# Transformer block with differential attention, gated linear recurrence and spatial gating

A Trainium2 kernel in Tile, and a series of changes to it. Each change is traced through the code, then its result is given.

The kernel modulates 512 tokens and 256 context tokens, then runs a 32-step attention loop (8 heads of 4 query tiles), a recurrent branch over 8 channel groups, a spatial gating branch and an output projection. Most matmul operands are split into a high and a low part, and `mm3` sums three products in PSUM. Projection weights are requested ahead through `want`, converted into four rotating slots, and handed out strictly in request order by `w_next`. TensorE follows the order of the code, while the other engines are scheduled as their operands and tile slots become ready. PSUM holds two one-bank `acc` tiles and three two-bank `big` tiles, and a tile waits for the readers of the slot's earlier tile.

## The inputs

The reference program's inputs, by name, type and shape:

~~~text
x: float32 [1, 512, 1024]
c: float32 [1, 1024]
ctx: float32 [1, 256, 1024]
c_ctx: float32 [1024]
w_ada: float32 [1, 1024, 3072]
b_ada: float32 [1, 3072]
w_in: float32 [1, 1024, 12288]
b_in: float32 [1, 12288]
conv_w: float32 [1, 4, 1024]
conv_b: float32 [1, 1024]
lru_wa: float32 [1, 2, 8, 128, 128]
lru_ba: float32 [1, 2, 1024]
lru_wx: float32 [1, 2, 8, 128, 128]
lru_bx: float32 [1, 2, 1024]
lru_lambda: float32 [1, 2, 1024]
diff_lambda: float32 [1, 4, 64]
diff_norm_g: float32 [1, 128]
sgu_ln_g: float32 [1, 1024]
sgu_ln_b: float32 [1, 1024]
sgu_w: float32 [1, 8, 128, 128]
sgu_b: float32 [1, 8, 128]
w_branch: float32 [1, 3, 1024, 1024]
w_out: float32 [1, 1024, 1024]
ln_g: float32 [1, 1024]
ln_b: float32 [1, 1024]
~~~

## The kernel

This version passes the check below. Parts that the changes do not touch are left out, as marked.

~~~python
from contextlib import ExitStack
import numpy as np
import concourse.bass as bass
import concourse.tile as tile
from concourse import mybir
from concourse.masks import make_identity
from concourse._compat import with_exitstack
F32 = mybir.dt.float32
F32R = mybir.dt.float32r
AF = mybir.ActivationFunctionType
ALU = mybir.AluOpType
PSUM = bass.MemoryType.PSUM
P = 128
D = 1024
KT = 8
T = 512
TC = 256
TA = T + TC
H = 8
CW = 256
ALPHA = 2.0 ** 0.25
EPS = 1e-5
@with_exitstack
def block_kernel(ctx, tc, x, c, cctx_in, c_ctx, w_ada, b_ada, w_in, b_in, conv_w, conv_b,
# ... lines 25 to 28 left out
    V, S, G, PE = nc.vector, nc.scalar, nc.gpsimd, nc.tensor
    def f(ap):
        return ap.bitcast(F32)
    ctx.enter_context(tc.manual_schedule(engines={nc.tensor.engine}))
    cp = ctx.enter_context(tc.tile_pool(name="cp", bufs=1))
    gp = ctx.enter_context(tc.tile_pool(name="gp", bufs=1))
    wp = ctx.enter_context(tc.tile_pool(name="wp", bufs=2))
    acc = ctx.enter_context(tc.tile_pool(name="acc", bufs=2, space=PSUM))
    big = ctx.enter_context(tc.tile_pool(name="big", bufs=3, space=PSUM))
    def acc_t(name):
        return acc.tile([P, 512], F32, tag="acc", name=name)
    def big_t(name):
        return big.tile([P, 1024], F32, tag="big", name=name)
    def split(dst_h, dst_l, src):
        S.copy(dst_h, src)
        V.tensor_tensor(dst_l, src, f(dst_h), ALU.subtract)
    def mm3(ps, A, B, asl, bsl, first=True, last=True):
        n = len(asl)
        for i in range(n):
            ah, al = A[0][asl[i]], A[1][asl[i]]
            bh, bl = B[0][bsl[i]], B[1][bsl[i]]
            PE.matmul(ps, ah, bh, start=(first and i == 0), stop=False)
            PE.matmul(ps, ah, bl, start=False, stop=False)
            PE.matmul(ps, al, bh, start=False, stop=(last and i == n - 1))
    def proj_cm(ps, W, X, n0, n1, ks=range(KT)):
        mm3(ps, W, X, [np.s_[:, k, :] for k in ks], [np.s_[:, k, n0:n1] for k in ks],
            0 in ks, KT - 1 in ks)
    def proj_th(ps, X, tt, W, half):
        mm3(ps, X, W, [np.s_[:, 4 * half + k, tt * P:(tt + 1) * P] for k in range(4)],
            [np.s_[:, k, :] for k in range(4)], half == 0, half == 1)
    def proj_tm(ps, X, tt, W, ks=range(KT)):
        mm3(ps, X, W, [np.s_[:, k, tt * P:(tt + 1) * P] for k in ks],
            [np.s_[:, k, :] for k in ks], 0 in ks, KT - 1 in ks)
    reqs, pieces, raws, parts, last = [], [], {}, {}, {}
    state = {"dma": 0, "conv": 0, "use": 0, "lo": G, "keep": None, "slot": 0}
    def want(kind, src, c0, slots=None):
        i, n = len(reqs), 1 if kind == "cm" else 2
        if slots is None:
            slots = [(state["slot"] + j) % 4 for j in range(n)]
        state["slot"] = slots[-1] + 1
        reqs.append((kind, src, c0, slots, [last.get(sl) for sl in slots]))
        for sl in slots:
            last[sl] = i
        pieces.extend([(i, 0)] if kind == "cm" else [(i, 0), (i, 1)])
    def retired(i):
        return i is None or (i < state["use"] - 1 and i != state["keep"])
    def w_dma():
        if state["dma"] >= len(pieces):
# ... lines 77 to 79 left out
        if kind == "cm":
            raw = wp.tile([P, KT, P], F32, tag="raw", bufs=3, name=f"raw{i}")
            nc.sync.dma_start(raw, src[:, c0:c0 + P].rearrange("(k p) c -> p k c", p=P))
        elif kind != "tm":
            raw = wp.tile([P, 2, 512], F32, tag="raw", bufs=3, name=f"raw{i}_{part}")
# ... lines 85 to 87 left out
        else:
            raw = wp.tile([P, KT // 2, CW], F32, tag="raw", bufs=3, name=f"raw{i}_{part}")
# ... lines 90 to 93 left out
    def w_conv(ahead=True):
# ... lines 95 to 97 left out
        if kind == "cm":
            t = wp.tile([P, 2, KT, P], F32R, tag=f"w{slots[0]}", bufs=1, name=f"w{i}")
            parts[i] = (t[:, 0], t[:, 1])
            h, l = parts[i]
        else:
            if part == 0:
                dims = [P, KT, CW] if kind == "tm" else [P, 4, 512]
                parts[i] = tuple(wp.tile(dims, F32R, tag=f"w{sl}", bufs=1, name=f"w{i}{n}")
# ... lines 106 to 108 left out
        state["hi"] = S.copy(h, raws[j])
        state["lo"].tensor_tensor(l, raws[j], f(h), ALU.subtract)
        state["conv"] += 1
        if ahead:
            w_dma()
    def pump(n=1):
        for _ in range(n):
            if state["conv"] >= len(pieces):
                return
            i, part = pieces[state["conv"]]
            if part == 0 and not all(retired(x) for x in reqs[i][4]):
                return
            w_conv()
    def w_next():
        i = state["use"]
        state["use"] += 1
        while state["conv"] < len(pieces) and pieces[state["conv"]][0] <= i:
            w_conv()
        return parts[i]
    win = w_in[0]
    def want_k(h, slots=None):
        want("cm", win, 3 * D + h * P, slots)
    def want_q(h, slots=None):
        want("cm", win, 2 * D + h * P, slots)
    def want_v(p, slots=None):
        want("tm", win, 4 * D + p * CW, slots)
    def want_gb(h, slots=None):
        want("cm", win, 5 * D + h * P, slots)
    fill = {-1: ([("gb", 0, 0)], []), 0: ([("gb", 1, 0)], []), 1: ([("gb", 2, 0)], [])}
    for p in range(3):
# ... lines 139 to 151 left out
    for i in sorted(fill):
        for kind, j, n in fill[i][0] + fill[i][1]:
            if n == 0:
                plan.append((kind, j, i))
    for h in range(2):
        want_k(h)
# ... lines 158 to 160 left out
    for kind, i, _ in plan:
# ... lines 162 to 165 left out
        else:
            want_k(i, (next(turns),))
            want_q(i, (next(turns),))
    want("cm", win, 0)
    for i in range(9):
        if i < 7:
            want("cm", win, (i + 1) * P)
        if i > 1:
            want("cm", win, D + (i - 2) * P)
        if i == 0:
            want("cm", win, 10 * D)
        if i > 0:
            want("cm", w_branch[0, 1], (i - 1) * P)
        if 0 < i < 8:
            want("cm", win, 10 * D + i * P)
    want("cm", win, D + 7 * P)
    def want_th(src, c0):
        for n in range(2):
            want(f"t{n}", src, c0, (2 * n, 2 * n + 1))
    for j in range(2):
        want_th(win, 7 * D + j * 512)
    for g in range(8):
        want("cm", win, 9 * D + g * P)
        want("cm", w_branch[0, 0], g * P)
    for j in range(2):
        want_th(win, 6 * D + j * 512)
    for g in range(8):
        want("cm", win, 8 * D + g * P)
    for g in range(8):
        want("cm", win, 11 * D + g * P)
    for g in range(8):
        want("cm", w_branch[0, 2], g * P)
    want_th(w_out[0], 0)
    for j in range(2, 4):
        want("tm", w_out[0], j * CW)
    ident = cp.tile([P, P], F32, name="ident")
    make_identity(nc, ident)
    ones = cp.tile([P, P], F32, name="ones")
    V.memset(ones, 1.0 / P)
    epst = cp.tile([P, 1], F32, name="epst")
    V.memset(epst, EPS)
    tiny = cp.tile([P, 1], F32, name="tiny")
    V.memset(tiny, 2.0 ** -100)
    halfc = cp.tile([P, 1], F32, name="halfc")
    V.memset(halfc, 0.5)
    hb = cp.tile([P, 8], F32, name="hb")
    vbg = cp.tile([P, 8], F32, name="vbg")
    sc16 = cp.tile([P, 16], F32, name="sc16")
    colB = cp.tile([P, P], F32, name="colB")
    colC = cp.tile([P, P], F32, name="colC")
    gcol = cp.tile([P, 1], F32, name="gcol")
    nlam = cp.tile([P, 1], F32, name="nlam")
    lam1 = cp.tile([P, 1], F32, name="lam1")
    vbias = cp.tile([P, 8], F32, name="vbias")
    n8sp = cp.tile([P, 16], F32, name="n8sp")
    p8sp = cp.tile([P, 16], F32, name="p8sp")
    xh = gp.tile([P, 2, KT, T], F32R, tag="x", name="xhl")
    X = (xh[:, 0], xh[:, 1])
    chl = gp.tile([P, 2, KT, TC], F32R, tag="c", name="chl")
    C = (chl[:, 0], chl[:, 1])
    def bcol(t):
        return colC[:, t:t + 1]
    pre = {}
    with tc.tile_pool(name="hd", bufs=1) as hd:
        colA = hd.tile([P, P], F32, name="colA")
        mods = hd.tile([P, 4, KT], F32, name="mods")
        xtok = hd.tile([P, 4, D], F32, name="xtok")
        ctok = hd.tile([P, 2, D], F32, name="ctok")
        rowA = hd.tile([P, P], F32, name="rowA")
# ... lines 235 to 238 left out
        w32 = hd.tile([P, KT, 32], F32, name="w32")
        V.memset(w32, 0.0)
        rowB = hd.tile([P, P], F32, name="rowB")
        rowC = hd.tile([P, P], F32, name="rowC")
        V.memset(rowB, 0.0)
        V.memset(rowC, 0.0)
        dl = hd.tile([P, 4, 64], F32, name="dl")
        adaw = {}
        def load_ada(r):
            for c0 in (256 * r, 1024 + 256 * r):
                adaw[c0] = hd.tile([P, KT, 256], F32, tag="ada", bufs=6, name=f"ada{c0}")
            n = KT // 2 if r == 0 else KT
            for k0 in range(0, KT, n):
                for c0 in (256 * r, 1024 + 256 * r):
                    nc.sync.dma_start(adaw[c0][:, k0:k0 + n],
                                      w_ada[0][k0 * P:(k0 + n) * P, c0:c0 + 256]
                                      .rearrange("(k p) c -> p k c", p=P))
        def load_x(r):
            cs = slice(256 * r, 256 * r + 256)
            nc.sync.dma_start(xtok[:, :, cs], x[0].rearrange("(t p) d -> p t d", p=P)[:, :, cs])
        def load_c(r):
            cs = slice(256 * r, 256 * r + 256)
            nc.sync.dma_start(ctok[:, :, cs],
                              cctx_in[0].rearrange("(t p) d -> p t d", p=P)[:, :, cs])
# ... lines 263 to 272 left out
        load_ada(1)
        w_conv(False)
        load_c(1)
        load_x(2)
# ... lines 277 to 280 left out
        load_c(3)
        tb = big_t("tcolA")
        PE.transpose(tb[:, 0:P], rowA, ident)
        V.tensor_copy(colA, tb[:, 0:P])
        sg = hd.tile([P, 16], F32, name="sg16")
# ... lines 286 to 290 left out
        def ada_mm(r):
            ps = acc_t(f"ada{r}")
            for k in range(KT):
                for j in range(4):
                    c0 = 256 * r + (1024 if j >= 2 else 0)
                    PE.matmul(ps[32 * j:32 * j + 32, 0:P], w32[:, k, :],
                              adaw[c0][:, k, (j % 2) * P:(j % 2) * P + P],
                              start=(k == 0), stop=(k == KT - 1), tile_position=(0, 32 * j))
            sb = hd.tile([P, P], F32, tag="adas", bufs=2, name=f"adas{r}")
            V.tensor_copy(sb, ps[:, 0:P])
            adas[r] = sb
        def ada_cols(r):
            tp = acc_t(f"adat{r}")
            PE.transpose(tp[:, 0:P], adas[r], ident)
            tv = tp[:, 0:P].rearrange("p (t j i) -> p t j i", t=2, j=2)
            for i in range(2):
                for sc in range(2):
                    o = 16 + 8 * sc + 2 * r
                    V.scalar_tensor_tensor(mods[:, 2 * i + sc, 2 * r:2 * r + 2], tv[:, sc, :, i],
                                           float(sc), colA[:, o:o + 2], op0=ALU.add, op1=ALU.add)
        def to_cm(r, i):
            tok, n = ((xtok, T), (ctok, TC))[i]
            tps = [big_t(f"x{i}_0")] if r == 0 else [acc_t(f"x{i}_{r}{j}") for j in range(2 - i)]
            pss = []
            for j in range(2):
                k = 2 * r + j
                ps = tps[j][:, 0:n] if len(tps) == 2 else tps[0][:, j * n:j * n + n]
                for tt in range(n // P):
                    PE.transpose(ps[:, tt * P:(tt + 1) * P], tok[:, tt, k * P:(k + 1) * P], ident)
                pss.append(ps)
            return pss
        def modulate(r, i, pss):
            dst, n = ((xh, T), (chl, TC))[i]
            for j in range(2):
                k = 2 * r + j
                xm = hd.tile([P, n], F32, tag=f"xm{i}", bufs=2, name=f"xm{i}_{k}")
                V.tensor_scalar(xm, pss[j], mods[:, 2 * i + 1, k:k + 1], mods[:, 2 * i, k:k + 1],
                                op0=ALU.mult, op1=ALU.add)
                S.copy(dst[:, 0, k, :], xm)
                (V if i == 0 else G).tensor_tensor(dst[:, 1, k, :], xm, f(dst[:, 0, k, :]),
                                                   ALU.subtract)
        x0 = to_cm(0, 0)
        ada_mm(0)
# ... lines 334 to 352 left out
        def more(name, r):
            j, h = int(name[-1] == "1") * 2 + int(name[0] == "q"), int(name[-1])
            ks = range(2 * r, 2 * r + 2)
            if name[:2] == "kc":
                proj_cm(pre["kc", h], parts[j], C, 0, TC, ks)
            else:
                proj_cm(pre[name[0], h], parts[j], X, 0, T, ks)
# ... lines 360 to 393 left out
        pr = hd.tile([P, 2, 64], F32, name="pr")
        V.tensor_tensor(pr, dl[:, 0:4:2, :], dl[:, 1:4:2, :], ALU.mult)
        l2 = hd.tile([P, 2], F32, name="l2")
        V.tensor_reduce(l2, pr, mybir.AxisListType.X, ALU.add)
        e2 = hd.tile([P, 2], F32, name="e2")
# ... lines 399 to 406 left out
    sp16 = {n: cp.tile([P, 16], F32, name="sp" + n) for n in ("ab", "mx", "y", "z2")}
    def softplus():
        lam = colB[:, 72:88]
        ab, mx, y, z2 = (sp16[n] for n in ("ab", "mx", "y", "z2"))
        z, q = p8sp, n8sp
        ops = [lambda: V.tensor_scalar(ab, lam, -1.0, None, op0=ALU.mult),
               lambda: V.tensor_scalar(mx, ab, 0.0, None, op0=ALU.max),
               lambda: V.tensor_tensor(ab, ab, lam, ALU.max),
               lambda: S.activation(y, ab, AF.Exp, scale=-1.0),
               lambda: V.tensor_scalar(z, y, 2.0, None, op0=ALU.add),
               lambda: V.reciprocal(z, z),
               lambda: V.tensor_tensor(z, z, y, ALU.mult),
               lambda: V.tensor_tensor(z2, z, z, ALU.mult),
               lambda: V.memset(q, 2.0 / 19)]
        for n in range(17, 0, -2):
            ops.append(lambda: V.tensor_tensor(q, q, z2, ALU.mult))
            ops.append(lambda n=n: V.tensor_scalar(q, q, 2.0 / n, None, op0=ALU.add))
        ops += [lambda: V.tensor_tensor(q, q, z, ALU.mult),
                lambda: V.tensor_tensor(q, q, mx, ALU.add),
                lambda: V.tensor_scalar(p8sp, q, 8.0, None, op0=ALU.mult),
                lambda: V.tensor_scalar(n8sp, q, -8.0, None, op0=ALU.mult)]
        for fn in ops:
            chore(0.08, "softplus", fn)
    ob = gp.tile([P, H, T], F32, tag="h", name="ob")
    shmask = [(i + 16) % 32 for i in range(32)]
    mp = tc.alloc_tile_pool(name="mp", bufs=1, side="right", reuse_waits="tile")
    a1 = tc.alloc_tile_pool(name="a1", bufs=1, side="right", reuse_waits="tile")
    at = tc.alloc_tile_pool(name="at", bufs=1, reuse_waits="tile")
    msb = mp.tile([P, 2, T], F32, tag="msb", name="msb")
    ropc = a1.tile([P, T], F32, name="ropc")
    rops = a1.tile([P, T], F32, name="rops")
# ... lines 438 to 441 left out
    def chore(cost, tag, fn, after=-1):
        chores.append((cost, tag, fn, after))
    turn = [None, -1]
    def drain(budget):
        while chores and budget > 0:
            tags, held = [], []
            for _, t, _, after in chores:
                if after > turn[1]:
                    held.append(t)
                elif t not in tags and t not in held:
                    tags.append(t)
            if not tags:
                return
            tag = tags[1] if len(tags) > 1 and turn[0] == tags[0] else tags[0]
            j = next(j for j, ch in enumerate(chores) if ch[1] == tag)
            cost, turn[0], fn, _ = chores.pop(j)
            budget -= cost
            fn()
    def drain_tag(tag):
        while any(ch[1] == tag for ch in chores):
            drain(0.01)
    zq = []
    def z_evac(ps, b, name):
        if name in ("k1", "q1"):
            z = ob[:, 6 + (name == "q1"), :]
            S.activation(z, ps, AF.Identity, bias=b)
            return z
        if len(zq) >= 2:
            drain_tag(zq.pop(0))
        z = a1.tile([P, T], F32, tag="z", bufs=2, name="z" + name)
        S.activation(z, ps, AF.Identity, bias=b)
        zq.append(name)
        return z
    def rope(z, name):
        t = {}
        def c0():
            t[0] = a1.tile([P, T], F32, tag="t1", bufs=2, name="t1" + name)
            V.stream_shuffle(t[0], z, shmask)
            V.tensor_tensor(z, z, ropc, ALU.mult)
        chore(1.3, name, c0)
        chore(0.6, name, lambda: V.tensor_tensor(t[0], t[0], rops, ALU.mult))
        chore(0.6, name, lambda: V.tensor_tensor(z, z, t[0], ALU.add),
              -1 if turn[1] < 0 else turn[1] + 1)
    def q_evac(h, ps):
# ... lines 486 to 488 left out
        def hi():
            qds[h] = at.tile([P, 2, T], F32R, tag="qd", bufs=2, name="qd" + n)
            S.mul(qds[h][:, 0, :], z, 0.125)
        def lo():
            qd = qds[h]
            V.scalar_tensor_tensor(qd[:, 1, :], z, 0.125, f(qd[:, 0, :]),
                                   op0=ALU.mult, op1=ALU.subtract)
        chore(0.1, n, hi, 4 * h - 5)
        chore(0.7, n, lo)
    def k_split(n, h, z, sl):
        def hi():
            if h not in kds:
                kds[h] = at.tile([P, 2, TA], F32R, tag="kd", bufs=2, name=f"kd{h}")
            S.copy(kds[h][:, 0, sl], z)
        def lo():
            kd = kds[h]
            V.tensor_tensor(kd[:, 1, sl], z, f(kd[:, 0, sl]), ALU.subtract)
        w = (sl.stop - sl.start) / 960
        chore(0.1, n, hi, 4 * h - 5)
        chore(w + 0.15, n, lo)
    def k_evac(h, ps):
        n = f"k{h}"
        z = z_evac(ps, bcol(24 + h), n)
        rope(z, n)
        k_split(n, h, z, slice(0, T))
    def kc_evac(h, ps):
        drain_tag(f"c{h - 1}")
        zc = a1.tile([P, TC], F32, tag="zc", bufs=1, name=f"zc{h}")
        S.activation(zc, ps, AF.Identity, bias=bcol(24 + h))
        k_split(f"c{h}", h, zc, slice(T, TA))
    def v_alloc(p, hs=(0, 1)):
        for h in (2 * p + i for i in hs):
            vhl[h] = (at.tile([P, 6, P], F32R, tag="vh", bufs=3, name=f"vh{h}"),
                      at.tile([P, 6, P], F32R, tag="vl", bufs=3, name=f"vl{h}"))
    def v_evac(p, tt, ps, hs=(0, 1)):
        for hh in hs:
            vh, vl = vhl[2 * p + hh]
            split(vh[:, tt, :], vl[:, tt, :], ps[:, hh * P:(hh + 1) * P])
    later = []
    def v_group(p, W, tt):
        if p == 0 and 2 <= tt < 5:
            ps = big_t(f"v{p}_{tt}")
        else:
            ps = acc_t(f"v{p}_{tt}")
        if tt < 4:
            proj_tm(ps[:, 0:CW], X, tt, W)
        else:
            proj_tm(ps[:, 0:CW], C, tt - 4, W)
        pump()
        if p > 0 and tt == 0:
            v_evac(p, tt, ps, (0,))
            later.append(lambda: (v_alloc(p, (1,)), v_evac(p, tt, ps, (1,))))
        else:
            v_evac(p, tt, ps)
    def ob_gate(h):
        G.tensor_tensor(ob[:, h, :], ob[:, h, :], sbs[h], ALU.mult)
    done = set()
    def units(kind, i):
        W = {}
        if kind == "qk":
            def u0():
                W[0] = w_next()
                ps = acc_t(f"k{i}")
                proj_cm(ps, W[0], X, 0, T)
                pump()
                k_evac(i, ps)
            def u1():
                ps = acc_t(f"kc{i}")
                proj_cm(ps[:, 0:TC], W[0], C, 0, TC)
                pump()
                kc_evac(i, ps[:, 0:TC])
            def u2():
                ps = acc_t(f"q{i}")
                proj_cm(ps, w_next(), X, 0, T)
                pump()
                q_evac(i, ps)
            return [(5.2, u0), (2.6, u1), (5.2, u2)]
        if kind == "v":
            def mk(tt):
                def u():
                    if tt == 0:
                        vhl["w", i] = w_next()
                        v_alloc(i, (0, 1) if i == 0 else (0,))
                        if i > 0:
                            state["keep"] = state["use"] - 1
                    v_group(i, vhl["w", i], tt)
                    if tt == 5:
                        state["keep"] = None
                return u
            return [(2.6, mk(tt)) for tt in range(6)]
        def half():
            W[0], W[1] = acc_t(f"gb{i}"), w_next()
            proj_cm(W[0], W[1], X, 0, T, range(KT // 2))
        def u():
            if 0 not in W:
                W[0], W[1] = acc_t(f"gb{i}"), w_next()
                proj_cm(W[0], W[1], X, 0, T, range(KT // 2))
            ps = W[0]
            proj_cm(ps, W[1], X, 0, T, range(KT // 2, KT))
            pump()
            sg = at.tile([P, T], F32, tag="sg", bufs=3, name=f"sgb{i}")
# ... lines 590 to 607 left out
    def hp(on):
        return tc.high_priority() if on else ExitStack()
    def scores(i):
        h, qt = divmod(i, 4)
        for t in (f"q{h}", f"k{h}", f"c{h}"):
            drain_tag(t)
        qs = slice(qt * P, (qt + 1) * P)
        sps = [big_t(f"s{i}_{m}") for m in range(2)]
        for sl in (slice(0, 512), slice(512, TA)):
            for j, (jq, jk) in enumerate(((0, 0), (0, 1), (1, 0))):
                for m in range(2):
                    a = slice(64 * m, 64 * m + 64)
                    PE.matmul(sps[m][:, sl], qds[h][a, jq, qs], kds[h][a, jk, sl],
                              start=(j == 0), stop=(j == 2), tile_position=(64 * m, 0))
        return sps
    def softmax(i, sps):
        sm = at.tile([P, 2], F32, tag="sm", bufs=2, name=f"sm{i}")
        mxn = at.tile([P, 2], F32, tag="mxn", bufs=2, name=f"mxn{i}")
        es[i] = []
        for m in range(2):
            V.tensor_reduce(mxn[:, m:m + 1], sps[m][:, 0:TA], mybir.AxisListType.X, ALU.max,
                            negate=True)
            e = at.tile([P, TA], F32, tag=f"e{m}", bufs=2 - m, name=f"e{m}_{i}")
            S.activation(e, sps[m][:, 0:TA], AF.Exp, bias=mxn[:, m:m + 1], accum_out=sm[:, m:m + 1])
            es[i].append(e)
        V.reciprocal(sm[:, 0:1], sm[:, 0:1])
        S.mul(es[i][0], es[i][0], sm[:, 0:1])
        sms[i] = sm
    def combine(i):
        sm, (e0, e1) = sms[i], es[i]
        V.reciprocal(sm[:, 1:2], sm[:, 1:2])
        V.tensor_tensor(sm[:, 1:2], sm[:, 1:2], nlam, ALU.mult)
        V.scalar_tensor_tensor(e0, e1, sm[:, 1:2], e0, op0=ALU.mult, op1=ALU.add)
    def transp(i):
        tp = big_t(f"t{i}")
        for kt in range(6):
            PE.transpose(tp[:, kt * P:(kt + 1) * P], es[i][0][:, kt * P:(kt + 1) * P], ident)
        return tp
    def wt_split(i, tp):
        h, qt = divmod(i, 4)
        if qt == 0:
            wts[h] = (at.tile([P, 6, T], F32R, tag="wth", name=f"wth{h}"),
                      at.tile([P, 6, T], F32R, tag="wtl", name=f"wtl{h}"))
        qs = slice(qt * P, (qt + 1) * P)
        src = tp[:, 0:TA].rearrange("p (k q) -> p k q", k=6)
        with hp(1):
            S.copy(wts[h][0][:, :, qs], src)
        with hp(1):
            V.tensor_tensor(wts[h][1][:, :, qs], src, f(wts[h][0][:, :, qs]), ALU.subtract)
    def values(h, alloc=acc_t):
        ps = alloc(f"o{h}")[:, 0:T]
        ix = [np.s_[:, kt, :] for kt in range(6)]
        mm3(ps, vhl[h], wts[h], ix, ix)
        sq = mp.tile([P, T], F32, tag="sq", name=f"sq{h}")
        S.activation(sq, ps, AF.Square, bias=vbias[:, h:h + 1])
        S.activation(ob[:, h, :], ps, AF.Identity, bias=vbg[:, h:h + 1], scale=gcol)
        return sq
    def rms(h, sq):
        pm = (acc_t if h < 7 else big_t)(f"ms{h}")
        r = slice(32 * (h % 4), 32 * (h % 4) + 32)
        PE.matmul(pm[r, 0:T], ones[:, 0:32], sq, start=True, stop=True,
                  tile_position=(0, 32 * (h % 4)))
        order[0] = S.copy(msb[r, h // 4, :], pm[r, 0:T])
        done.add(h)
        if h in sbs:
            ob_gate(h)
    def after_scores(i, sqs):
        h, qt = divmod(i, 4)
        if qt == 0 and h > 0:
            sqs.append((h - 1, values(h - 1)))
        wt_split(i, transp(i))
    def finish(sqs):
        while sqs:
            rms(*sqs.pop(0))
    lraw, lws, xcs, xhl2, RIA, has, sgs = {}, {}, {}, {}, {}, {}, {}
    NJ = T + 2 + TC
    def lru_dma(g):
        wl = l1.tile([P, 4, P], F32, tag="lw", bufs=1, name=f"lw{g}")
        for j, w in enumerate((lru_wa, lru_wx)):
            nc.sync.dma_start(wl[:, j:4:2, :], w[0, :, g].rearrange("d p q -> p d q"))
        lraw[g] = wl
    def lru_hi(g):
        lws[g] = [l1.tile([P, 4, P], F32R, tag="lwh", bufs=1, name=f"lwh{g}"), None]
        S.copy(lws[g][0], lraw[g])
    def lru_w(g):
        if g not in lws:
            lru_hi(g)
        lws[g][1] = lr.tile([P, 4, P], F32R, tag="lwl", bufs=1, name=f"lwl{g}")
        V.tensor_tensor(lws[g][1], lraw[g], f(lws[g][0]), ALU.subtract)
        if g < 7:
            lru_dma(g + 1)
    def pad_alloc():
        pad = l1.tile([P, 773], F32, name="pad")
        for a, b in ((0, 2), (514, 516), (772, 773)):
            V.memset(pad[:, a:b], 0.0)
        return pad
    def conv_in(g, ps, lat):
        if lat:
            S.activation(pad[:, 2:514], ps, AF.Identity, bias=bcol(g))
        else:
            S.activation(pad[:, 516:772], ps, AF.Identity, bias=bcol(g))
    def conv(g):
        xc = l1.tile([P, NJ], F32, tag="xc", bufs=2, name=f"xc{g}")
        V.tensor_scalar(xc, pad[:, 0:NJ], colB[:, g:g + 1], colB[:, 32 + g:33 + g],
                        op0=ALU.mult, op1=ALU.add)
        for jj in range(1, 4):
            V.scalar_tensor_tensor(xc, pad[:, jj:jj + NJ], colB[:, 8 * jj + g:8 * jj + g + 1], xc,
                                   op0=ALU.mult, op1=ALU.add)
        xcs[g] = xc
    sqs = []
    us = {}
    for kind, j, _ in plan:
        us[kind, j] = units(kind, j)
    def do_fill(lst):
        for kind, j, n in lst:
            us[kind, j][n][1]()
    do_fill(fill[-1][0])
    for i in range(4 * H):
        sps = scores(i)
        turn[1] = i
        with hp(1):
            softmax(i, sps)
        drain(1.6)
        with hp(1):
            combine(i)
        before, behind = fill.get(i, ([], []))
        do_fill(before)
        if i > 0:
            after_scores(i - 1, sqs)
        while later:
            later.pop(0)()
        drain(2.5)
        for u in behind:
            do_fill([u])
            finish(sqs)
            drain(1.0)
        finish(sqs)
        if i == 20:
            softplus()
        if i == 28:
            a1.release()
            l1 = tc.alloc_tile_pool(name="l1", bufs=1, side="right", reuse_waits="tile")
            lru_dma(0)
            pad = pad_alloc()
        pump()
    drain(99)
    after_scores(31, sqs)
    W = w_next()
    ps = acc_t("xa0")
    proj_cm(ps, W, X, 0, T)
    pump()
    with tc.high_priority():
        conv_in(0, ps, True)
    ps = acc_t("xac0")
    proj_cm(ps[:, 0:TC], W, C, 0, TC)
    with tc.high_priority():
        conv_in(0, ps[:, 0:TC], False)
        conv(0)
        lru_hi(0)
    sqs.append((7, values(7, big_t)))
    finish(sqs)
    def act(out, in_, fn, **kw):
        with tc.issue_after(order[0].ins):
            order[0] = S.activation(out, in_, fn, **kw)
    dr = ctx.enter_context(tc.tile_pool(name="dr", bufs=1, space=bass.MemoryType.DRAM))
    rs_d = dr.tile([H, T], F32, name="rs_d")
# ... lines 774 to 779 left out
    g2 = ctx.enter_context(tc.tile_pool(name="g2", bufs=1, reuse_waits="tile"))
    hs = g2.tile([P, 2, KT, T], F32R, tag="hs", name="hsB")
    HS = (hs[:, 0], hs[:, 1])
    pa_d = dr.tile([KT, P, T], F32, name="pa_d")
    lr = tc.alloc_tile_pool(name="lr", bufs=1, reuse_waits="tile")
    state["lo"] = V
    def hs_b(n, hs_):
        rsb = mp.tile([P, len(hs_), T], F32, tag=("sq", "msb")[len(hs_) - 1], name=f"rsb{n}")
        for j, h in enumerate(hs_):
            nc.sync.dma_start(rsb[:, j, :], rs_d[h].partition_broadcast(P))
        for j, h in enumerate(hs_):
            V.tensor_tensor(ob[:, h, :], ob[:, h, :], rsb[:, j, :], ALU.mult)
            split(hs[:, 0, h, :], hs[:, 1, h, :], ob[:, h, :])
    def conv_split(g):
        xch = lr.tile([P, NJ], F32R, tag="xch", bufs=1, name=f"xch{g}")
        xcl = lr.tile([P, NJ], F32R, tag="xcl", bufs=1, name=f"xcl{g}")
        S.copy(xch, xcs[g])
        V.tensor_tensor(xcl, xcs[g], f(xch), ALU.subtract)
        xhl2[g] = (xch, xcl)
    def gates(g, d):
        RI = []
        for w in range(2):
            ps = big_t(f"ri{g}{d}{w}")
            for sl in (slice(0, 512), slice(512, NJ)):
                mm3(ps[:, sl], lws[g], xhl2[g], [np.s_[:, 2 * d + w, :]], [np.s_[:, sl]])
            t = lr.tile([P, NJ], F32, tag=f"ri{w}", bufs=3, name=f"rt{g}{d}{w}")
            c = 40 + 16 * w + 8 * d + g
            act(t, ps[:, 0:NJ], AF.Sigmoid, bias=colB[:, c:c + 1])
            RI.append(t)
        R, I = RI
        V.tensor_tensor(I, I, xcs[g], ALU.mult)
        RIA[g, d] = (R, I, lr.tile([P, NJ], F32, tag="a", bufs=3, name=f"a{g}{d}"))
    def decay(g):
        for d in range(2):
            R, _, A = RIA[g, d]
            act(A, R, AF.Exp, scale=n8sp[:, 8 * d + g:8 * d + g + 1])
            act(R, R, AF.Tanh, scale=p8sp[:, 8 * d + g:8 * d + g + 1])
        for d in range(2):
            R, _, A = RIA[g, d]
            a2 = lr.tile([P, NJ], F32, tag="a2", bufs=1, name=f"a2{g}{d}")
            S.activation(a2, A, AF.Square)
            V.scalar_tensor_tensor(R, a2, 1.0, R, op0=ALU.add, op1=ALU.mult)
    def lru_sqrt(g):
        for d in range(2):
            R = RIA[g, d][0]
            act(R, R, AF.Sqrt, bias=tiny)
    def lru_scan(g):
        ha = lr.tile([P, T], F32, tag="ha", bufs=2, name=f"ha{g}")
# ... lines 828 to 838 left out
                V.tensor_tensor_scan(h[:, 0:512][:, ::-1], a[:, 0:512][:, ::-1],
                                     bt[:, 0:512][:, ::-1], h[:, 514:515], ALU.mult, ALU.add)
                V.tensor_tensor(ha, ha, h[:, 0:512], ALU.add)
        has[g] = ha
    def sig(ps, c, tag, name):
        t = (mp if tag == "sq" else lr).tile([P, T], F32, tag=tag, bufs=1, name=name)
        act(t, ps, AF.Sigmoid, bias=bcol(c))
        return t
    def branch_a(g):
        ps = acc_t(f"ga{g}")
        proj_cm(ps, w_next(), X, 0, T)
        pump()
        t = sig(ps, 8 + g, "sq", f"sga{g}")
        V.scalar_tensor_tensor(has[g], ps, bcol(8 + g), has[g], op0=ALU.add, op1=ALU.mult)
        V.tensor_tensor(has[g], has[g], t, ALU.mult)
        G.dma_start(pa_d[g], has[g])
    macc = None
    def merge_gate(g):
        ps = acc_t(f"gt1{g}")
        proj_cm(ps, w_next(), X, 0, T)
        pump()
        sgs[g] = sig(ps, 80 + g, "sgm", f"sgm1{g}")
    def merge_b(g):
        ps = acc_t(f"y1{g}")
        proj_cm(ps, w_next(), HS, 0, T)
        pump()
        V.tensor_tensor(macc[:, g, :], ps, sgs[g], ALU.mult)
    with tc.high_priority():
        lru_w(0)
        conv_split(0)
    for i in range(9):
# ... lines 870 to 872 left out
        if i < 7:
            W = w_next()
            ps = (acc_t if i else big_t)(f"xa{i + 1}")[:, 0:T]
            proj_cm(ps, W, X, 0, T)
            pump()
            conv_in(i + 1, ps, True)
            ps = (acc_t if i else big_t)(f"xac{i + 1}")
            proj_cm(ps[:, 0:TC], W, C, 0, TC)
            conv_in(i + 1, ps[:, 0:TC], False)
            conv(i + 1)
        if i > 1:
            branch_a(i - 2)
        if i == 0:
            merge_gate(0)
        if i < 8:
            gates(i, 0)
        if i > 0:
            merge_b(i - 1)
        if i < 8:
            gates(i, 1)
            if i > 0:
                merge_gate(i)
            decay(i)
        if i < 7:
            lru_w(i + 1)
            conv_split(i + 1)
        if i == 0:
            for n, hs_ in enumerate(((0, 1), (2,), (3, 4), (5,), (6, 7))):
                hs_b(n, hs_)
            macc = gp.tile([P, KT, T], F32, tag="h", name="macc")
    branch_a(7)
    lr.release()
    l1.release()
    mp.release()
    g3 = ctx.enter_context(tc.tile_pool(name="g3", bufs=1, reuse_waits="tile"))
    sp = tc.alloc_tile_pool(name="sp", bufs=1, reuse_waits="tile")
    def silu_gate(col0, hsrc, hset, name, ps=None, before=None):
        for g in range(8):
            if ps is None:
                ps = (big_t if name == "ga" and g < 4 else acc_t)(f"{name}{g}")[:, 0:T]
                proj_cm(ps, w_next(), X, 0, T)
                pump()
            if before is not None:
                before(g)
            sg = sp.tile([P, T], F32, tag="sg", bufs=2, name=f"sg{name}{g}")
# ... lines 918 to 920 left out
            V.tensor_tensor(sg, sg, hsrc(g), ALU.mult)
            split(hset[:, 0, g, :], hset[:, 1, g, :], sg)
            ps = None
    def bcast(src, name):
        t = sp.tile([P, D], F32, tag="bc", bufs=2, name=name)
        nc.sync.dma_start(t, src.partition_broadcast(P))
        return t
    bvv = bcast(b_in[0, 7 * D:8 * D], "bvv")
    pa = g3.tile([P, KT, T], F32, tag="h2", name="pa")
    hsA = g2.tile([P, 2, KT, T], F32R, tag="hs", name="hsA")
# ... lines 931 to 933 left out
    def proj_tokens(dst, bias, name, then=None):
        for j in range(2):
            cs = slice(j * 512, j * 512 + 512)
            bk = [big_t(f"{name}{j}_{t}") for t in range(2)]
            for half in range(2):
                W = w_next()
                for tt in (0, 2, 1, 3):
# ... lines 941 to 943 left out
                    if half == 1:
                        done = V.tensor_tensor(dst[:, tt, cs], ps, bias[:, cs], ALU.add)
                if then is not None:
                    then(2 * j + half, done if half else None)
    vz = sp.tile([P, 4, D], F32, name="vz")
    def hs_a(step, done):
        if step != 1:
            return
        with tc.issue_after(state["hi"].ins):
            for g in range(8):
                S.copy(hsA[:, 0, g, :], pa[:, g, :])
        with tc.issue_after(done.ins):
            for g in range(8):
                V.tensor_tensor(hsA[:, 1, g, :], pa[:, g, :], f(hsA[:, 0, g, :]), ALU.subtract)
    proj_tokens(vz, bvv, "sv", hs_a)
    lg = bcast(sgu_ln_g[0], "lg")
    lb = bcast(sgu_ln_b[0], "lb")
    mv = sp.tile([P, 4, 2], F32, name="mv")
    rs = sp.tile([P, 4], F32, name="rs")
    def ln_stats():
        for tt in range(4):
            st = sp.tile([P, 2, 6], F32, tag="st", bufs=2, name=f"st{tt}")
            for i in range(2):
                V.bn_stats(st[:, i, :], vz[:, tt, i * 512:(i + 1) * 512])
            V.bn_aggr(mv[:, tt, :], st)
        S.activation(rs, mv[:, :, 1], AF.Sqrt, bias=epst)
        V.reciprocal(rs, rs)
    def ln_apply(tt):
        V.tensor_scalar(vz[:, tt, :], vz[:, tt, :], mv[:, tt, 0:1], rs[:, tt:tt + 1],
                        op0=ALU.subtract, op1=ALU.mult)
        V.tensor_tensor(vz[:, tt, :], vz[:, tt, :], lg, ALU.mult)
        V.tensor_tensor(vz[:, tt, :], vz[:, tt, :], lb, ALU.add)
    wss = []
    wsall = sp.tile([P, 8, P], F32, name="wsall")
    nc.sync.dma_start(wsall, sgu_w[0].rearrange("g p q -> p g q"))
    def sgu_w_prep(g):
        ws = wsall[:, g, :]
        tp = big_t(f"wst{g}")
        PE.transpose(tp[:, 0:P], ws, ident)
        wsh = sp.tile([P, P], F32R, tag=f"wsh{g}", name=f"wsh{g}")
        wsl = sp.tile([P, P], F32R, tag=f"wsl{g}", name=f"wsl{g}")
        split(wsh, wsl, tp[:, 0:P])
        wss.append((wsh, wsl))
    ln_stats()
    for g in range(8):
        ps = acc_t(f"gt0{g}")
        proj_cm(ps, w_next(), X, 0, T)
        pump()
        sgm = sp.tile([P, T], F32, tag="sg", bufs=2, name=f"sgm0{g}")
        S.activation(sgm, ps, AF.Sigmoid, bias=bcol(72 + g))
        ps = acc_t(f"y0{g}")
        proj_cm(ps, w_next(), (hsA[:, 0], hsA[:, 1]), 0, T)
        pump()
# ... lines 997 to 1001 left out
    u = gp.tile([P, 4, D], F32, tag="c", name="u")
    proj_tokens(u, bcast(b_in[0, 6 * D:7 * D], "bu"), "u")
    def sgu_mm(g):
        vnh = sp.tile([P, 4, P], F32R, tag="vnh", bufs=1, name=f"vnh{g}")
        vnl = sp.tile([P, 4, P], F32R, tag="vnl", bufs=1, name=f"vnl{g}")
        gs = slice(g * P, (g + 1) * P)
        split(vnh, vnl, vz[:, :, gs])
        ps = big_t(f"sgu{g}")[:, 0:T].rearrange("p (n c) -> p n c", n=4)
        mm3(ps, wss[g], (vnh, vnl), [np.s_[:, :]], [np.s_[:, :, :]])
        V.scalar_tensor_tensor(u[:, :, gs], ps, colB[:, 88 + g:89 + g], u[:, :, gs], op0=ALU.add,
                               op1=ALU.mult)
    sut = {}
    def su_before(g):
        if g < 7:
            sgu_mm(g + 1)
        tp = big_t(f"su{g}")
        for tt in range(4):
            PE.transpose(tp[:, tt * P:(tt + 1) * P], u[:, tt, g * P:(g + 1) * P], ident)
        sut[g] = tp[:, 0:T]
    sgu_mm(0)
    hsC = g2.tile([P, 2, KT, T], F32R, tag="hs", name="hsC")
    silu_gate(8, lambda g: sut[g], hsC, "gc", before=su_before)
    sgc = g3.tile([P, KT, T], F32, tag="h2", name="sgc")
    for g in range(8):
        ps = acc_t(f"gt2{g}")
        proj_cm(ps, w_next(), X, 0, T)
        pump()
        S.activation(sgc[:, g, :], ps, AF.Sigmoid, bias=bcol(88 + g))
    sp.release()
    op = ctx.enter_context(tc.tile_pool(name="op", bufs=1, reuse_waits="tile"))
    lg = op.tile([P, D], F32, name="lgo")
    nc.sync.dma_start(lg, ln_g[0].partition_broadcast(P))
    lb = op.tile([P, D], F32, name="lbo")
    nc.sync.dma_start(lb, ln_b[0].partition_broadcast(P))
    gt = op.tile([P, D], F32, name="gt")
    nc.sync.dma_start(gt, b_ada[0, 2 * D:3 * D].partition_broadcast(P))
    adg = {}
    w32 = op.tile([P, KT, 32], F32, name="w32o")
    V.memset(w32, 0.0)
    V.tensor_copy(w32[:, :, 0], sc16[:, 0:8])
    def gate_load(r):
        for j in range(4):
            c0 = 2 * D + j * 256 + r * P
            t = op.tile([P, KT, P], F32, tag=f"adg{j}", name=f"adg{r}{j}")
            nc.sync.dma_start(t, w_ada[0][:, c0:c0 + P].rearrange("(k p) c -> p k c", p=P))
            adg[j] = t
    def gate_row(r):
        ps = big_t(f"gr{r}")
        for k in range(KT):
            for j in range(4):
                PE.matmul(ps[32 * j:32 * j + 32, 0:P], w32[:, k, :], adg[j][:, k, :],
                          start=(k == 0), stop=(k == KT - 1), tile_position=(0, 32 * j))
        sb = op.tile([P, P], F32, tag="grs", bufs=2, name=f"grs{r}")
        V.tensor_copy(sb, ps[:, 0:P])
        gb = op.tile([P, 4, P], F32, tag="grb", bufs=1, name=f"grb{r}")
# ... lines 1057 to 1061 left out
    xr = gp.tile([P, 4, D], F32, tag="c", name="xr")
    mhl = gp.tile([P, 2, KT, T], F32R, tag="x", name="mhl")
    for g in range(8):
        ps = acc_t(f"y2{g}")
        proj_cm(ps, w_next(), (hsC[:, 0], hsC[:, 1]), 0, T)
        pump()
# ... lines 1068 to 1077 left out
    M = (mhl[:, 0], mhl[:, 1])
    sto = op.tile([P, 4, 3, 6], F32, name="sto")
    def residual(tt, c0, n, ps, j):
        cs = slice(c0, c0 + n)
        tm = op.tile([P, 512], F32, tag="tm", bufs=2, name=f"tm{tt}_{j}")
        V.tensor_tensor(tm[:, 0:n], ps, gt[:, cs], ALU.mult)
        V.scalar_tensor_tensor(xr[:, tt, cs], xr[:, tt, cs], ALPHA, tm[:, 0:n], op0=ALU.mult,
                               op1=ALU.add)
        V.bn_stats(sto[:, tt, j, :], xr[:, tt, cs])
    def outp(tt, j, W):
        ps = acc_t(f"out{tt}_{j}")[:, 0:CW]
        proj_tm(ps, M, tt, W)
        pump()
        residual(tt, j * CW, CW, ps, j - 1)
    bk = [big_t(f"out{t}") for t in range(2)]
    for half in range(2):
        W = w_next()
# ... lines 1095 to 1102 left out
    for tt in range(4):
        outp(tt, 2, W2)
        outp(tt, 3, W3)
        mv = op.tile([P, 2], F32, tag="mvo", bufs=2, name=f"mvo{tt}")
        V.bn_aggr(mv, sto[:, tt])
        rs = op.tile([P, 1], F32, tag="rso", bufs=2, name=f"rso{tt}")
        S.activation(rs, mv[:, 1:2], AF.Sqrt, bias=epst)
        V.reciprocal(rs, rs)
        nm = op.tile([P, 1], F32, tag="nmo", bufs=2, name=f"nmo{tt}")
# ... lines 1112 to 1125 left out
_INS = ["x", "c", "ctx", "c_ctx", "w_ada", "b_ada", "w_in", "b_in", "conv_w", "conv_b",
        "lru_wa", "lru_ba", "lru_wx", "lru_bx", "lru_lambda", "diff_lambda", "diff_norm_g",
        "sgu_ln_g", "sgu_ln_b", "sgu_w", "sgu_b", "w_branch", "w_out", "ln_g", "ln_b"]
_OUTS = [((1, T, D), "float32")]
# ... lines 1130 to 1143 left out
def kernel(**inputs):
# ... lines 1145 to 1152 left out
    for name, a in given.items():
        arrays[f"in_{name}_dram"] = a
        args.append(nc.dram_tensor(f"in_{name}_dram", a.shape, _mybir.dt.from_np(a.dtype),
                                   kind="ExternalInput").ap())
    for i, (shape, dtype) in enumerate(_OUTS):
        dt = _mybir.dt.from_np(np.dtype(dtype))
        args.append(nc.dram_tensor(f"out_{i}_dram", shape, dt, kind="ExternalOutput").ap())
# ... lines 1160 to 1164 left out
~~~

## The check

Each version is built for the chip and then run in the instruction-level simulator with its race detector on. The run must end, and the outputs must be finite and agree with the reference within bounds. A version can fail by a data race (a PSUM bank conflict among them), a semaphore race, a deadlock, NaN or inf, wrong values, a read of memory that it has not written, or a refusal by the build. The simulator fills memory that was never written with NaN and refuses most reads of bytes that still belong to an earlier tile. Tile gives a tile its slot at its first write; tiles of one tag take their slots in the order in which the code first writes them, while other ready work may be reordered; a deadlock over slots is found when the kernel is built.

## Change 1, to the kernel above

This one passes the check and is taken as given; a later change starts from it.

~~~diff
--- before.py
+++ after.py
@@ -174,9 +174,11 @@
             want("cm", win, D + (i - 2) * P)
         if i == 0:
             want("cm", win, 10 * D)
+        if i == 1:
+            want("cm", win, 11 * D - 7 * P)
         if i > 0:
             want("cm", w_branch[0, 1], (i - 1) * P)
-        if 0 < i < 8:
+        if 1 < i < 8:
             want("cm", win, 10 * D + i * P)
     want("cm", win, D + 7 * P)
     def want_th(src, c0):
@@ -671,11 +673,6 @@
         done.add(h)
         if h in sbs:
             ob_gate(h)
-    def after_scores(i, sqs):
-        h, qt = divmod(i, 4)
-        if qt == 0 and h > 0:
-            sqs.append((h - 1, values(h - 1)))
-        wt_split(i, transp(i))
     def finish(sqs):
         while sqs:
             rms(*sqs.pop(0))
@@ -721,6 +718,8 @@
     def do_fill(lst):
         for kind, j, n in lst:
             us[kind, j][n][1]()
+    def head_out(i):
+        sqs.append((i // 4 - 1, values(i // 4 - 1)))
     do_fill(fill[-1][0])
     for i in range(4 * H):
         sps = scores(i)
@@ -732,8 +731,14 @@
             combine(i)
         before, behind = fill.get(i, ([], []))
         do_fill(before)
+        held = i > 4 and i % 4 == 1
         if i > 0:
-            after_scores(i - 1, sqs)
+            tp = transp(i - 1)
+            if held and later:
+                head_out(i)
+                held = False
+            if not held:
+                wt_split(i - 1, tp)
         while later:
             later.pop(0)()
         drain(2.5)
@@ -742,6 +747,9 @@
             finish(sqs)
             drain(1.0)
         finish(sqs)
+        if held:
+            sqs.append((i // 4 - 1, values(i // 4 - 1)))
+            wt_split(i - 1, tp)
         if i == 20:
             softplus()
         if i == 28:
@@ -751,7 +759,7 @@
             pad = pad_alloc()
         pump()
     drain(99)
-    after_scores(31, sqs)
+    wt_split(31, transp(31))
     W = w_next()
     ps = acc_t("xa0")
     proj_cm(ps, W, X, 0, T)
@@ -788,13 +796,15 @@
         for j, h in enumerate(hs_):
             nc.sync.dma_start(rsb[:, j, :], rs_d[h].partition_broadcast(P))
         for j, h in enumerate(hs_):
-            V.tensor_tensor(ob[:, h, :], ob[:, h, :], rsb[:, j, :], ALU.mult)
-            split(hs[:, 0, h, :], hs[:, 1, h, :], ob[:, h, :])
+            G.tensor_tensor(ob[:, h, :], ob[:, h, :], rsb[:, j, :], ALU.mult)
+            with tc.issue_after(parted[1].ins):
+                split(hs[:, 0, h, :], hs[:, 1, h, :], ob[:, h, :])
+    parted = {}
     def conv_split(g):
         xch = lr.tile([P, NJ], F32R, tag="xch", bufs=1, name=f"xch{g}")
         xcl = lr.tile([P, NJ], F32R, tag="xcl", bufs=1, name=f"xcl{g}")
         S.copy(xch, xcs[g])
-        V.tensor_tensor(xcl, xcs[g], f(xch), ALU.subtract)
+        parted[g] = V.tensor_tensor(xcl, xcs[g], f(xch), ALU.subtract)
         xhl2[g] = (xch, xcl)
     def gates(g, d):
         RI = []
@@ -845,7 +855,7 @@
         act(t, ps, AF.Sigmoid, bias=bcol(c))
         return t
     def branch_a(g):
-        ps = acc_t(f"ga{g}")
+        ps = (acc_t if g < 6 else big_t)(f"ga{g}")[:, 0:T]
         proj_cm(ps, w_next(), X, 0, T)
         pump()
         t = sig(ps, 8 + g, "sq", f"sga{g}")
@@ -886,7 +896,7 @@
             merge_gate(0)
         if i < 8:
             gates(i, 0)
-        if i > 0:
+        if i > 1:
             merge_b(i - 1)
         if i < 8:
             gates(i, 1)
@@ -896,6 +906,8 @@
         if i < 7:
             lru_w(i + 1)
             conv_split(i + 1)
+        if i == 1:
+            merge_b(0)
         if i == 0:
             for n, hs_ in enumerate(((0, 1), (2,), (3, 4), (5,), (6, 7))):
                 hs_b(n, hs_)
~~~

## Change 2, on top of change 1

~~~diff
--- before.py
+++ after.py
@@ -748,7 +748,7 @@
             drain(1.0)
         finish(sqs)
         if held:
-            sqs.append((i // 4 - 1, values(i // 4 - 1)))
+            head_out(i)
             wt_split(i - 1, tp)
         if i == 20:
             softplus()
@@ -855,7 +855,7 @@
         act(t, ps, AF.Sigmoid, bias=bcol(c))
         return t
     def branch_a(g):
-        ps = (acc_t if g < 6 else big_t)(f"ga{g}")[:, 0:T]
+        ps = acc_t(f"ga{g}")
         proj_cm(ps, w_next(), X, 0, T)
         pump()
         t = sig(ps, 8 + g, "sq", f"sga{g}")
~~~

The change replaces the inline append after `finish(sqs)` with a call to `head_out(i)` and makes `branch_a` take its PSUM tile from `acc` for every `g`. Two things are to be checked: whether the two `acc` slots serve `branch_a(6)`, `merge_b(7)` and `branch_a(7)` without a wait cycle, and whether `head_out(i)` issues `values` for the same head, ahead of `wt_split(i - 1, tp)`.

Round 7 takes `acc` tiles for `branch_a(5)`, `merge_b(6)` and `merge_gate(7)`. Round 8 skips the `xa` block and the gates, and takes tiles for `branch_a(6)` and `merge_b(7)`; `branch_a(7)` follows the loop. `merge_b(6)` is freed by its multiply, which also frees `sgm` for the Sigmoid that empties `merge_gate(7)`. `branch_a(6)` is read by a Sigmoid into `"sq"`, freed by the product in `branch_a(5)`, and by a VectorE operation on `has[6]`. That entry is looked up while `branch_a(6)` is traced, so its scan stands earlier. TensorE follows code order, and each reader needs only work traced before it. No slot waits on a later taker.

`head_out(i)` evaluates `i // 4 - 1` twice and appends to `sqs`, the list that `finish(sqs)` empties. At `i` of 9 both forms give head 1. The call stands on the line before `wt_split(i - 1, tp)`, so the matmuls that read the old `wth` and `wtl` are traced before the copy and the subtraction that take their slots for head 2.

Verdict: it passes the check.

Result: the version passed the check.

## Change 3, to the kernel above

~~~diff
--- before.py
+++ after.py
@@ -174,9 +174,11 @@
             want("cm", win, D + (i - 2) * P)
         if i == 0:
             want("cm", win, 10 * D)
+        if i == 1:
+            want("cm", win, 11 * D - 7 * P)
         if i > 0:
             want("cm", w_branch[0, 1], (i - 1) * P)
-        if 0 < i < 8:
+        if 1 < i < 8:
             want("cm", win, 10 * D + i * P)
     want("cm", win, D + 7 * P)
     def want_th(src, c0):
~~~

The change moves the weight request for columns `10 * D + P`, written `11 * D - 7 * P`, ahead of the first `w_branch[0, 1]` request in the `i == 1` round. Two things are to be checked: whether the order of `want` calls matches the order in which `merge_b(0)` and `merge_gate(1)` call `w_next`, and whether the rotation of the four weight slots still respects `retired`.

`w_next` takes no name: it returns `parts[i]` for `i = state["use"]` and adds one, so each call receives the next request in request order. In round 1 the requests are now columns `2 * P`, then `11 * D - 7 * P`, which is 10368 or `10 * D + P`, then `w_branch[0, 1]` from column 0. The loop that consumes them is unchanged: the `xa2` projection, `merge_b(0)`, then `merge_gate(1)`. So `merge_b(0)` multiplies `HS` by gate columns of `w_in`, and `merge_gate(1)` multiplies `X` by branch columns.

Both requests are `"cm"` tiles of one slot each, so the slot sequence, the request numbers and the tests in `retired` stay as they were. Shapes agree too, and neither the build nor the race detector has anything to refuse.

`macc[:, 0, :]` receives the wrong product. `sgs[1]` is the Sigmoid of a wrong projection, and `merge_b(1)` multiplies it into `macc[:, 1, :]`. From round 2 the two orders agree again, so 256 of the 1024 merged channels are finite and wrong, and the output disagrees with the reference.

Verdict: it gives wrong values.

Result: the version gave wrong values.

~~~text
output 0 (1, 512, 1024): relative error 1.326e-01 (under 2e-2 is asked for); farthest at (0, 378, 910): -9.391931533813477 for -14.284566879272461
~~~

## Change 4, to the kernel above

~~~diff
--- before.py
+++ after.py
@@ -845,7 +845,7 @@
         act(t, ps, AF.Sigmoid, bias=bcol(c))
         return t
     def branch_a(g):
-        ps = acc_t(f"ga{g}")
+        ps = (acc_t if g < 6 else big_t)(f"ga{g}")[:, 0:T]
         proj_cm(ps, w_next(), X, 0, T)
         pump()
         t = sig(ps, 8 + g, "sq", f"sga{g}")
~~~

The change makes `branch_a` take its PSUM tile from `big` instead of `acc` for `g` of 6 and 7, and slices the tile to `T` columns. Two things are to be checked: whether the three `big` slots can serve `branch_a(6)`, `branch_a(7)` and the following `silu_gate` tiles without a wait cycle, and whether the sliced tile keeps each matmul output within one bank.

The calls `gates(7, 0)` and `gates(7, 1)` took four tiles from the three `big` slots, each read by one Sigmoid through `act`. Round 8 calls no `gates`, so `branch_a(6)` and `branch_a(7)` take the next two. Those four Sigmoids are traced earlier and need nothing from them. `branch_a(6)` is read by a Sigmoid into `"sq"`, freed by the product in `branch_a(5)`, and by a VectorE operation on `has[6]`, which is looked up while the call is traced and so was scanned earlier. The next printed `big` tiles, in `proj_tokens`, are traced after both calls and wait for readers traced before them. The printed `silu_gate` call is named `"gc"`, so its projections use `acc`, and `su_before` takes its `big` tiles well after. No circle forms.

A `big` tile is 1024 fp32 columns, 4096 bytes per partition. The slice `[:, 0:T]` covers the first 512, which is 2048 bytes. The Trainium skill's page on PSUM gives a bank as 2 KiB per partition and lets a matmul write one bank. Each matmul in `mm3` therefore stays in the tile's first bank, and both readers take the same 512 columns.

Verdict: it passes the check.

Result: the version passed the check.
